# A change to a kernel

A Trainium2 kernel in raw Bass. Each change is traced through the code before it is run; then its result is given, and at the end why.

## The inputs

From the reference program:

~~~python
D_MODEL = 2048
BATCH = 1
SEQ = 256
DEPTH = 1
DEC_BATCH = 8
DEC_SEQ = 1
PAST_LEN = 256
PAGE_SIZE = 128
N_META = 16
SB_HEADS = 16
SB_HEAD_DIM = 64
D_ATTN = SB_HEADS * SB_HEAD_DIM
SB_SCALE = SB_HEAD_DIM ** -0.5
SB_BIAS_INIT = -7.0
Q_BLOCK = 128
D_CONV = D_MODEL // 2
CONV_WIDTH = 31
PEER_HEADS = 8
PEER_N_KEYS = 128
PEER_N_EXPERTS = PEER_N_KEYS * PEER_N_KEYS
PEER_QUERY_DIM = 256
PEER_HALF = PEER_QUERY_DIM // 2
PEER_TOPK = 16
PEER_TOKEN_CHUNK = 128
IN_COLS = 3 * D_ATTN + 2 * D_CONV + 2 * D_MODEL
SPLITS = (D_ATTN, 2 * D_ATTN, 3 * D_ATTN, 3 * D_ATTN + 2 * D_CONV, 3 * D_ATTN + 2 * D_CONV + D_MODEL)
RMS_EPS = 1e-6
LN_EPS = 1e-5
kernel_name = "hybrid_stickbreak_conformer_peer_step"
_drawn_inputs = setup_inputs
def setup_inputs(seed: int = 0) -> dict:
    key = jax.random.key(seed)
    ks = jax.random.split(key, 24)
    n_pages = PAST_LEN // PAGE_SIZE
    n_used = DEC_BATCH * n_pages
    n_pool = n_used + (n_used + 3) // 4
    f32 = jnp.float32
    def nrm(k, shape, scale):
        return jax.random.normal(k, shape, f32) * scale
    page_table = jax.random.permutation(ks[0], n_pool)[:n_used].reshape(DEC_BATCH, n_pages).astype(jnp.int32)
    return {
        'x_prompt': nrm(ks[1], (BATCH, SEQ, D_MODEL), 1.0),
        'x_sample': nrm(ks[2], (DEC_BATCH, DEC_SEQ, D_MODEL), 1.0),
        'cache_k': nrm(ks[3], (DEPTH, n_pool, PAGE_SIZE, SB_HEADS, SB_HEAD_DIM), 1.0),
        'cache_v': nrm(ks[4], (DEPTH, n_pool, PAGE_SIZE, SB_HEADS, SB_HEAD_DIM), 1.0),
        'state_conv': nrm(ks[5], (DEPTH, DEC_BATCH, CONV_WIDTH - 1, D_CONV), 0.5),
        'page_table': page_table,
        'meta_tokens': nrm(ks[6], (N_META, D_MODEL), 1.0),
        'norm_mix_g': 1.0 + nrm(ks[7], (DEPTH, D_MODEL), 0.02),
        'w_in': nrm(ks[8], (DEPTH, D_MODEL, IN_COLS), D_MODEL ** -0.5),
        'sb_bias': SB_BIAS_INIT + nrm(ks[22], (DEPTH, SB_HEADS), 0.1),
        'w_dw': nrm(ks[9], (DEPTH, CONV_WIDTH, D_CONV), CONV_WIDTH ** -0.5),
        'b_dw': nrm(ks[10], (DEPTH, D_CONV), 0.02),
        'conv_ln_g': 1.0 + nrm(ks[11], (DEPTH, D_CONV), 0.02),
        'conv_ln_b': nrm(ks[12], (DEPTH, D_CONV), 0.02),
        'w_branch_attn': nrm(ks[13], (DEPTH, D_ATTN, D_MODEL), D_ATTN ** -0.5),
        'w_branch_conv': nrm(ks[14], (DEPTH, D_CONV, D_MODEL), D_CONV ** -0.5),
        'w_out': nrm(ks[15], (DEPTH, D_MODEL, D_MODEL), D_MODEL ** -0.5),
        'norm_ffn_g': 1.0 + nrm(ks[16], (DEPTH, D_MODEL), 0.02),
        'w_query': nrm(ks[17], (DEPTH, D_MODEL, PEER_HEADS * PEER_QUERY_DIM), D_MODEL ** -0.5),
        'sub_keys': nrm(ks[18], (DEPTH, 2, PEER_N_KEYS, PEER_HALF), PEER_HALF ** -0.5),
        'expert_u': nrm(ks[19], (DEPTH, PEER_N_EXPERTS, D_MODEL), D_MODEL ** -0.5),
        'expert_v': nrm(ks[20], (DEPTH, PEER_N_EXPERTS, D_MODEL), 0.5 * PEER_HEADS ** -0.5),
        'norm_final_g': 1.0 + nrm(ks[21], (D_MODEL,), 0.02),
    }
def setup_inputs(seed=0):
    import zlib
    import numpy as np
    out = dict(_drawn_inputs(seed))
    spreads = {}
    factors = {'cache_k': 3.058,
     'cache_v': 2.873,
     'sb_bias': 8.0,
     'b_dw': 3.749,
     'conv_ln_g': 4.952,
     'conv_ln_b': 5.439,
     'w_branch_attn': 2.854,
     'norm_ffn_g': 4.301,
     'norm_final_g': 2.759}
    for name, (base, spread) in spreads.items():
        noise = np.random.default_rng([zlib.crc32(name.encode()), seed]).standard_normal(out[name].shape)
        drawn = base * np.exp(spread * noise) if base else spread * noise
        out[name] = __import__('jax').numpy.asarray(drawn.astype(out[name].dtype))
    for name, factor in factors.items():
        out[name] = (out[name] * factor).astype(out[name].dtype)
    return out
~~~

## The kernel

This version passes the check below. Parts that the changes do not touch are left out, as marked.

~~~python
from contextlib import ExitStack
import concourse.bass as bass
from concourse import mybir
F32 = mybir.dt.float32
F32R = mybir.dt.float32r
U32 = mybir.dt.uint32
I32 = mybir.dt.int32
ACT = mybir.ActivationFunctionType
ALU = mybir.AluOpType
AX_X = mybir.AxisListType.X
P = 128
D = 2048
KD = D // P
SEQ, DEC, META = 256, 8, 16
LIVE = SEQ + DEC
NT = LIVE + META
HEADS, HD = 16, 64
DA = HEADS * HD
KA = DA // P
DC = 1024
KC = DC // P
# ... lines 22 to 41 left out
TG = 32
# ... lines 43 to 55 left out
def program(nc, ctx, weights, xT, gains, u_tiles, expert_v, v_rows, cache_k, cache_v, stateT, page_table, sb_bias,
          w_dwT, conv_vecs, sub_keysT, yT, kvT, conv_p, conv_s):
    at = {}
    base = 16512
    def place(name, offset, shape, dt=F32):
        size = 4
        for n in shape[1:]:
            size *= n
        t = nc.alloc_sbuf_tensor_at(name, shape, dt, offset=base + offset)
        at[name] = -(-(offset + size) // 32) * 32
        return t
# ... lines 67 to 79 left out
    neg_tri = place("neg_tri", at["rows"], [P, P])
    neg_ones = place("neg_ones", at["neg_tri"], [P, P])
    mask = place("mask", at["neg_ones"], [P, P])
# ... lines 83 to 93 left out
    assert at["poff"] <= early
    X = 38400
    assert early <= X
# ... lines 97 to 101 left out
    attn = place("attn", at["yc"], [P, KA, LIVE])
    qkv = place("qkv", at["attn"], [P, 3 * KA, NT])
    work = place("work", at["qkv"], [P, 4, NT])
# ... lines 105 to 107 left out
    Z = at["tmp"]
    h = [place("h_hi", Z, [P, KD, NT], F32R), place("h_lo", Z + 17920, [P, KD, NT], F32R)]
    PADC = TAPS - 1
    cv = place("cv", at["h_lo"], [P, KC, PADC + META + SEQ])
    st = place("st", at["cv"], [P, KC * DEC * PADC + PADC])
    sg = place("sg", at["st"], [P, NT])
    stp = place("stp", at["sg"], [P, DEC, PADC])
    stn = place("stn", at["stp"], [P, KC, DEC])
    sqs = place("sqs", Z + 17920, [P, KD, NT])
    qb = [place("qb0", X, [P, DA]), place("qb1", X + 11 * 1056, [P, DA])]
    prod = place("prod", at["qb0"], [P, DA])
    q8 = place("q8", at["qb0"], [DEC, DA])
    zd = place("zd", X + 8 * 1056, [P, DEC, PAGES, HEADS])
    ed = place("ed", at["zd"], [P, DEC, PAGES, HEADS])
    sd = place("sd", at["ed"], [P, DEC, PAGES, HEADS])
    assert at["sd"] <= X + 11 * 1056 and at["qb1"] <= X + 16 * 1056
    ring = place("ring", X + 16 * 1056, [P, 4, DA])
    assert at["ring"] <= Y
    GH = 4
    ZW, ZM = GH * 384, 256
    z = place("z", Y, [P, ZW + ZM])
    e = place("e", at["z"], [P, ZW + ZM])
# ... lines 130 to 137 stand in the diff
    bm4 = place("bm4", at["m16"], [GH * META, HEADS // GH, GH])
    bm = place("bm", at["bm4"], [GH * META, HEADS // GH])
# ... lines 140 to 149 stand in the diff
    mx = [place("mx_hi", QK + 33792, [P, KD, LIVE], F32R), place("mx_lo", QK + 50688, [P, KD, LIVE], F32R)]
    t2 = place("t2", at["mx_lo"], [P, 2, LIVE])
    W2 = Y + 110592
    work2 = place("work2", W2, [P, 4, LIVE])
    acc2 = place("acc2", at["work2"], [P, LIVE])
    rstd2 = place("rstd2", at["acc2"], [P, LIVE])
    root2 = place("root2", at["rstd2"], [P, LIVE])
    tmp2 = place("tmp2", at["root2"], [P, LIVE])
    raw2 = [place("raw2_hi", QK, [P, KD, LIVE], F32R), place("raw2_lo", QK + 16896, [P, KD, LIVE], F32R)]
    W = place("W", Y, [P, NK, TD])
    cT = place("cT", at["W"], [P, 2, TD])
    wT = place("wT", at["cT"], [P, 2, TD], F32R)
    lhot = place("lhot", at["wT"], [P, 2, GT, NK], F32R)
    rhot = place("rhot", at["lhot"], [P, 2, GT, 2, NK], F32R)
    urg = place("urg", at["W"], [P, 2, 4, TD])
    gacc = place("gacc", at["urg"], [P, 2, HALF * P])
    gsel = place("gsel", Y, [P, 2, 2, PH * PK])
    scratch = place("scratch", Y, [P, NK * LIVE])
    assert at["gacc"] <= at["scratch"] and at["rhot"] <= at["scratch"]
# ... lines 169 to 189 left out
    assert offs[0] <= NK * LIVE
# ... lines 191 to 194 left out
    assert at["gidx"] <= 212800
# ... lines 196 to 198 left out
    assert at["whl1"] <= at["chosen"] and at["dist"] <= at["scratch"] + 8 * TT * PH * PK
# ... lines 200 to 202 left out
    assert at["half_sum"] <= at["fin_r"]
    gat = [place(f"gat{b}", at["fin_r"] + 4096 * b, [P, HALF * P]) for b in range(2)]
    assert at["gat1"] <= Y
    ps = ctx.enter_context(nc.psum_tensor("ps", [P, 8, 512], F32))
# ... lines 207 to 211 left out
    def sem(name):
        return ctx.enter_context(nc.semaphore(name))
# ... lines 214 to 231 left out
    def split_hi(act, q0, k):
        act.wait_ge(raw_in[k // 2 % RAW], 2 * q0 + 16 * (k // (2 * RAW)) + 16)
        act.wait_ge(mm_done, q0 + k + 1)
        nc.scalar.copy(hi[k % SPLIT][:], raw_quarter(k)).then_inc(hi_done, 1)
    def split_lo(dve, q0, k):
        dve.wait_ge(hi_done, q0 + k + 2 * RAW + 1)
        dve.wait_ge(mm_done, q0 + k + 1)
        nc.vector.tensor_tensor(lo[k % SPLIT][:], raw_quarter(k), hi[k % SPLIT][:].bitcast(F32),
                                ALU.subtract).then_inc(lo_done, 1)
# ... lines 241 to 257 left out
    def pe_pairs(pe, first, last, rhs, n):
        with pe.Fori(first, last) as i:
# ... lines 260 to 265 left out
    def act_pairs(act, first, last, even, odd):
        with act.Fori(first, last) as i:
# ... lines 268 to 306 left out
    def norm_hi_part(act, parts, slots, s, j, count, n):
        act.wait_ge(norm_ready, count + 1)
        nc.scalar.copy(parts[0][:, j, 0:n], slots[:, s, 0:n]).then_inc(norm_hi, 1)
    def norm_lo_part(dve, parts, slots, s, j, count, n):
        dve.wait_ge(norm_hi, count + 1)
        nc.vector.tensor_tensor(parts[1][:, j, 0:n], slots[:, s, 0:n], parts[0][:, j, 0:n].bitcast(F32),
                                ALU.subtract).then_inc(norm_lo, 1)
    def pe_tile_follow(pe, i, b, rhs, n, ready, count):
        for r in range(4):
            pe.wait_ge(ready, count + QT * (r + 1))
            quarter_products(pe, 8 * i, 4 * b + r, ps[:, b, 0:n], rhs, QT * r, n, r == 0, r == 3)
    x_in = [sem(f"x_in{c}") for c in range(4)]
    gain_in, vec_in, const_ready = sem("gain_in"), sem("vec_in"), sem("const_ready")
    raw_h_hi, raw_h_lo = sem("raw_h_hi"), sem("raw_h_lo")
    fill0, glu_done = sem("fill0"), sem("glu_done")
    x_sq, x_sum, st_free, st_new = sem("x_sq"), sem("x_sum"), sem("st_free"), sem("st_new")
    rows_ready, part_ready, out_done, kv_done = sem("rows_ready"), sem("part_ready"), sem("out_done"), sem("kv_done")
    conv_done, tap_done = sem("conv_done"), sem("tap_done")
    page_in = [sem(f"page_in{s}") for s in range(4)]
    page_used, zd_done, q_tr, q8_done = sem("page_used"), sem("zd_done"), sem("q_tr"), sem("q8_done")
    q_out_dram, pick_done, epad_zero = sem("q_out_dram"), sem("pick_done"), sem("epad_zero")
    qb_in = [sem("qb_in0"), sem("qb_in1")]
    vm_ready, dec_out = sem("vm_ready"), sem("dec_out")
    d_act, d_vec, d_pe, d_vec2 = sem("d_act"), sem("d_vec"), sem("d_pe"), sem("d_vec2")
    bd_made, bd_ready, at_hi, at_lo = sem("bd_made"), sem("bd_ready"), sem("at_hi"), sem("at_lo")
# ... lines 332 to 337 stand in the diff
    NG = HEADS // GH
    NP = DEC * PAGES
    NORM_AT = [1, 2, 3, 4, 5, 6, 8, 9, 10, 12, 13, 14, 16, 17, 19, 20]
    def norm_at(step):
        return NORM_AT.index(step) if step in NORM_AT else None
    GATE_TILES = 2 * (PAIR_IN - PAIR_GLU)
    PAIR_K = PAIR_Q + 1
    PAIR_SOFT = PAIR_K + DEC
    PAIR_PAGES = PAIR_SOFT + 2
    Z_AFTER = [-1, 7, 15, 23]
    T_AFTER = [4, 12, 20, 28]
    O_AFTER = [6, 14, 22, 30]
    TAPS_LEFT = KC * (TAPS - 1)
    def slot(i):
        return 2 * (i % 2) + i // 2
    def main_of(t, i):
        return t[:, 256 * slot(i):256 * slot(i) + 256]
    def last_of(t, i):
        return t[:, 1024 + P * slot(i):1024 + P * slot(i) + P]
    def main_bank(i):
        return ps[:, 2 + i % 2, 256 * (i // 2):256 * (i // 2) + 256]
    def last_bank(i):
        return ps[:, 4, P * slot(i):P * slot(i) + P]
    def taps_of(t):
        return range(TAPS_LEFT * t // GATE_TILES, TAPS_LEFT * (t + 1) // GATE_TILES)
    with nc.Block() as block:
        @block.sync
        def _(sp):
# ... lines 366 to 372 left out
            def stream(first, last):
                with sp.Fori(first, last) as i:
# ... lines 375 to 379 left out
            sp.dma_start(kvT.rearrange("(j p) t -> p j t", p=P), qkv[:, KA:3 * KA, :]).then_inc(kv_done, 16)
            stream(PAIR_V + 2, PAIR_GLU + 2)
            sp.wait_ge(conv_done, 3 * KC)
            sp.dma_start(conv_p.rearrange("(j p) t -> p j t", p=P), cv[:, :, META + SEQ:]).then_inc(kv_done, 16)
# ... lines 384 to 389 left out
        def _(pool):
# ... lines 391 to 396 left out
            nc.gpsimd.memset(neg_tri[:], -1.0).then_inc(const_ready, 1)
            nc.gpsimd.memset(mask[:], 1.0).then_inc(const_ready, 1)
            nc.gpsimd.memset(neg_ones[:], -1.0).then_inc(const_ready, 1)
# ... lines 400 to 405 left out
            nc.gpsimd.affine_select(out=neg_tri[:], in_=neg_tri[:], compare_op=ALU.is_ge, fill=0.0, base=0,
# ... lines 407 to 428 left out
            nc.gpsimd.memset(kvbd[:], 0.0).then_inc(bd_made, 1)
            nc.gpsimd.memset(selb[:], 0.0).then_inc(bd_made, 1)
            nc.gpsimd.memset(m16[:], 1.0).then_inc(bd_made, 1)
            nc.gpsimd.memset(z[:, ZW:ZW + ZM], 0.0).then_inc(bd_ready, 1)
            nc.gpsimd.memset(epad[:], 0.0).then_inc(epad_zero, 1)
            nc.gpsimd.affine_select(out=tri16[:].rearrange("p (a b) -> p a b", a=GH),
                                    in_=neg_tri[0:GH * META, 0:GH * META].rearrange("p (a b) -> p a b", a=GH),
                                    compare_op=ALU.is_ge, fill=0.0, base=META - 1, pattern=[[META, GH], [0, META]],
                                    channel_multiplier=-1).then_inc(bd_ready, 1)
            pool.wait_ge(bd_made, 3)
            nc.gpsimd.memset(selb[:, 3 * META:4 * META], -1.0).then_inc(bd_ready, 1)
            nc.gpsimd.affine_select(out=m16[:], in_=m16[:], compare_op=ALU.is_ge, fill=0.0, base=0,
                                    pattern=[[-META, GH]], channel_multiplier=1).then_inc(bd_made, 1)
            pool.wait_ge(bd_made, 4)
            nc.gpsimd.affine_select(out=m16[:], in_=m16[:], compare_op=ALU.is_ge, fill=0.0, base=META - 1,
                                    pattern=[[META, GH]], channel_multiplier=-1).then_inc(bd_ready, 1)
# ... lines 445 to 458 left out
            for r in range(2):
                for odd in range(2):
                    c = 2 * META * odd + META * r
                    pool.wait_ge(bd_ready, 4 + 2 * r + odd)
                    nc.gpsimd.tensor_copy(
                        kvbd[HD * r:HD * r + HD].rearrange("p (j o) c -> p j o c", o=2)[:, :, odd, c:c + META],
                        qkv[HD * r:HD * r + HD, KA:3 * KA].rearrange("p (j o) t -> p j o t", o=2)[:, :, odd, LIVE:NT])\
# ... lines 466 to 471 left out
            nc.gpsimd.tensor_copy(st[:, PADC:PADC + KC * DEC * PADC].rearrange("p (q t) -> p q t", t=PADC)[:, :, 0],
                                  stn[:].rearrange("p j b -> p (j b)")).then_inc(st_new, 1)
        @block.scalar
        def _(act):
# ... lines 476 to 489 left out
            def copy_out(b):
                def f(i):
                    nc.scalar.copy(qkv[:, 2 * i + b, :], ps[:, b, 0:NT]).then_inc(tile_free[b], 1)
# ... lines 493 to 496 left out
            def gate_out(i, b):
                nc.scalar.copy(gates[:, 2 * (i - PAIR_GLU) + b, :], ps[:, b, 0:LIVE]).then_inc(tile_free[b], 1)
            def hi_one(t, r):
                split_hi(act, 8 * (PAIR_GLU + t // 2), 4 * (t % 2) + AHEAD + r)
            def out(t):
                tile_done(act, PAIR_GLU + t // 2, t % 2)
                gate_out(PAIR_GLU + t // 2, t % 2)
            def gate_tile(t):
                for r in range(4):
                    hi_one(t, r)
                out(t)
            def keep_z(g):
                act.wait_ge(z_ready, 2 * (g + 1))
                for i in (0, 2, 1, 3):
                    nc.scalar.activation(main_of(z, i), main_bank(i), ACT.Identity,
                                         bias=bias[:, GH * g + i:GH * g + i + 1]).then_inc(z_kept, 1)
                act.wait_ge(last_ready, 2 * (g + 1))
                for i in (0, 2, 1, 3):
                    nc.scalar.activation(last_of(z, i), last_bank(i), ACT.Identity,
                                         bias=bias[:, GH * g + i:GH * g + i + 1]).then_inc(z_kept, 1)
# ... lines 517 to 566 left out
                                [:, :, c, :, HEADS * c:HEADS * c + HEADS],
                                zd[:].rearrange("p (S c w) g h -> p S c (w g) h", S=2, c=2)[:, :, c],
                                ACT.Exp).then_inc(d_act, 1)
            for g in range(NG):
                t = Z_AFTER[g] + 1
                hi_one(t, 0)
                keep_z(g)
                hi_one(t, 1)
                abs_z(g)
                for r in (2, 3):
                    hi_one(t, r)
                hi_one(t + 1, 0)
                out(t)
                exp_z(g)
                for r in (1, 2, 3):
                    hi_one(t + 1, r)
                hi_one(t + 2, 0)
                out(t + 1)
                ln_z(g)
# ... lines 586 to 592 stand in the diff
                for r in (1, 2, 3):
                    hi_one(t + 5, r)
                out(t + 5)
                if g == NG - 1:
                    act.wait_ge(z_ready, 2 * NG)
                    act.wait_ge(last_ready, 2 * NG)
                    act.wait_ge(zm_ready, NG)
                    act.wait_ge(o_done, 3)
                    act.wait_ge(d_vec, 3)
                    nc.scalar.copy(at_p[0][:, 0:KA // 2], attn[:, 0:KA // 2]).then_inc(at_hi, 1)
                gate_tile(t + 6)
                gate_tile(t + 7)
        @block.tensor
        def _(pe):
            pe.sem_inc(o_done, 1)
            pe.sem_inc(mm_done, SPLIT)
            pe.wait_ge(fill0, 3)
            for _ in range(5):
# ... lines 611 to 626 left out
            for j in range(KA):
                m = pe.transpose(ps[0:DEC, 2 + j // 4, P * (j % 4):P * (j % 4) + P], qkv[:, j, SEQ:LIVE], ident[:])
# ... lines 629 to 631 left out
            def gate_tile(t):
                pe.wait_ge(tile_free[t % 2], PAIR_GLU + t // 2 + 1)
                pe_tile(pe, PAIR_GLU + t // 2, t % 2, h, LIVE)
            def head(g, i):
                r, j = HD * (i % 2), 2 * g + i // 2
                return qkv[r:r + HD, j], qkv[r:r + HD, KA + j]
            def values(g):
                pe.wait_ge(o_done, g + 1)
                for blk in range(2):
                    for j in range(2):
                        m = pe.transpose(ps[:, 5, P * (2 * blk + j):P * (2 * blk + j) + P], qkv[:, 2 * KA + 2 * g + j, P * blk:P * blk + P],
                                         ident[:])
                m.then_inc(vt_ready, 1)
                for j in range(2):
                    pe.transpose(ps[0:GH * META, 7, ZM + P * j:ZM + P * j + P], kvbd[:, KA + 2 * g + j, :],
                                 ident[:])
            def scores(g):
                for i in range(GH):
                    q, k = head(g, i)
                    m = pe.matmul(main_bank(i), k[:, 0:P], q[:, 0:SEQ], start=True, stop=True)
                    if i >= 2:
                        m.then_inc(z_ready, 1)
                for r in range(2):
                    if r:
                        pe.wait_ge(last_ready, 2 * g + 1)
                    for i in (r, 2 + r):
                        q, k = head(g, i)
                        m = pe.matmul(last_bank(i), k[:, P:SEQ], q[:, P:SEQ], start=True, stop=True)
                    m.then_inc(last_ready, 1)
                for j in range(2):
                    m = pe.matmul(ps[0:GH * META, 7, 0:ZM], kvbd[:, 2 * g + j, :], qkv[:, 2 * g + j, 0:SEQ],
# ... lines 663 to 682 stand in the diff
                pe.wait_ge(a_ready, g + 1)
                for j in range(2):
                    pe.matmul(ps[:, 6, 256 * j:256 * j + 256], vb[:, j, :], e[0:GH * META, ZW:], start=True,
                              stop=False, skip_group_check=True)
                    for r in range(2):
                        i = 2 * j + r
                        o = ps[HD * r:HD * r + HD, 6, 256 * j:256 * j + 256]
                        pe.matmul(o, vn[:, 0, j, HD * r:HD * r + HD], main_of(e, i), start=False,
                                  stop=False, skip_group_check=True)
                        m = pe.matmul(o[:, P:256], vn[:, 1, j, HD * r:HD * r + HD], last_of(e, i),
                                      start=False, stop=True, skip_group_check=True)
                m.then_inc(o_ready, 1)
            def suffix_decode():
                pe.wait_ge(d_vec, 2)
                pe.matmul(ps[:, 6, 0:256], neg_tri[:], sd[:], start=True, stop=False)
                pe.matmul(ps[:, 6, 0:256].rearrange("p (b g h) -> p b g h", b=DEC, g=PAGES)[:, :, 0, :], neg_ones[:],
                          sd[:, :, 1, :], start=False, stop=True).then_inc(d_pe, 1)
            def page_outputs(q):
# ... lines 701 to 708 left out
            def pick_heads(S):
                pe.wait_ge(vm_ready, S + 1)
                for j in range(KA):
# ... lines 712 to 730 left out
            for t in range(GATE_TILES):
                gate_tile(t)
                if t in T_AFTER:
                    suffix_sums(T_AFTER.index(t))
                if t in O_AFTER:
                    if t == O_AFTER[0]:
                        pe.wait_ge(d_vec, 3)
                    outputs(O_AFTER.index(t))
                if t in Z_AFTER:
                    values(Z_AFTER.index(t))
                    scores(Z_AFTER.index(t))
        @block.vector
        def _(dve):
# ... lines 744 to 746 left out
            for c in range(4):
                dve.wait_ge(x_in[c], 16)
                for j in range(QT * c, QT * c + QT):
                    dve.wait_ge(raw_h_hi, j + 1)
                    nc.vector.scalar_tensor_tensor(out=h2[1][:, j, :], in0=x[:, j, 0:LIVE], scalar=gain[:, 0, j:j + 1],
                                                   in1=h2[0][:, j, :].bitcast(F32), op0=ALU.mult,
                                                   op1=ALU.subtract).then_inc(raw_h_lo, 1)
                if c < AHEAD:
                    split_lo(dve, 0, c)
            def q_out(t):
                tile_done(dve, t // 2, t % 2)
                bank = t if t < 4 else t % 2
                nc.vector.scalar_tensor_tensor(out=qkv[:, t, 0:LIVE], in0=ps[:, bank, 0:LIVE], scalar=HD ** -0.5,
# ... lines 760 to 784 left out
                            dve.wait_ge(norm_lo, j - 3)
                            dve.wait_ge(norm_hi, j - 3)
                        norm_scaled(x, work, j % 4, j, 0, rstd, NT)
                    j = norm_at(step - 2)
                    if j is not None:
                        norm_lo_part(dve, h, work, j % 4, j, j, NT)
                if t > 1:
                    q_out(t)
            dve.wait_ge(vec_in, 16 * 5)
            dve.wait_ge(part_ready, 1)
            vchain(nc.vector.tensor_copy(page_f[:], pages[:]))
            vwait(dve)
            nc.vector.tensor_scalar(rows[:], page_f[:], float(P), part[:, 0:1], ALU.mult,
                                    ALU.add).then_inc(rows_ready, 1)
            four(split_lo, dve, PAIR_Q, 0)
            dve.wait_ge(q_tr, 1)
            nc.vector.tensor_copy(q8[:], ps[0:DEC, 2:4, :].rearrange("p a b -> p (a b)")).then_inc(q8_done, 1)
            four(split_lo, dve, PAIR_Q, 1)
            dve.wait_ge(const_ready, 10 + KC)
            nc.vector.tensor_reduce(heads8[:].rearrange("p w g c -> p (w g c)"),
                                    ident[:].rearrange("p (b h) -> p b h", h=HEADS), AX_X, ALU.add)\
                .then_inc(pick_done, 1)
            nc.vector.tensor_reduce(mk16[:], ident[:].rearrange("p (b h) -> p h b", h=HEADS), AX_X, ALU.add)\
                .then_inc(pick_done, 1)
            dve.wait_ge(pick_done, 2)
            nc.vector.tensor_tensor(sel[:], heads8[:, :, 0, :].rearrange("p w c -> p c w"),
                                    heads8[:, :, 1, :].rearrange("p w c -> p c w"), ALU.add).then_inc(pick_done, 2)
            def page_products(b, g):
                dve.wait_ge(page_in[2 * (b % 2) + g], 16 * (b // 2) + 16)
                dve.wait_ge(qb_in[b % 2], 16 * (b // 2) + 16)
                if 2 * b + g:
                    dve.wait_ge(zd_done, 2 * b + g)
                nc.vector.tensor_tensor(prod[:], ring[:, 2 * (b % 2) + g, :], qb[b % 2][:], ALU.mult)\
                    .then_inc(page_used, 1)
            def page_sums(b, g):
                dve.wait_ge(page_used, 2 * b + g + 1)
                nc.vector.tensor_reduce(zd[:, b, g, :], prod[:].rearrange("p (h d) -> p h d", h=HEADS), AX_X,
                                        ALU.add).then_inc(zd_done, 1)
            def page_heads(S):
                dve.wait_ge(page_used, NP + 8 * S + 8)
                nc.vector.tensor_tensor(vm[S][:].rearrange("p (h d) -> p h d", h=HEADS),
                                        ps[:, 2 + 2 * S:4 + 2 * S, :].rearrange("p a (h d) -> p (a h) d", d=HD),
                                        spread(mk16[:], 2, HD), ALU.mult).then_inc(vm_ready, 1)
            def glu_out(c):
# ... lines 829 to 831 left out
                nc.vector.tensor_tensor(cv[:, c, PADC + META:], ps[:, 1, 0:SEQ], sg[:, 0:SEQ], ALU.mult)\
                    .then_inc(conv_done, 1)
                nc.vector.tensor_tensor(cv[:, c, PADC:PADC + META], ps[:, 1, LIVE:NT], sg[:, LIVE:NT], ALU.mult)\
                    .then_inc(conv_done, 1)
                nc.vector.tensor_tensor(stn[:, c, :], ps[:, 1, SEQ:LIVE], sg[:, SEQ:LIVE], ALU.mult)\
# ... lines 837 to 840 left out
            def first_tap(c):
                nc.vector.tensor_scalar(yc[:, c, 0:SEQ], cv[:, c, META:META + SEQ], dw[:, c, 0:1],
                                        cvec[:, 0, c:c + 1], ALU.mult, ALU.add).then_inc(tap_done, 1)
            dve.wait_ge(const_ready, 10 + KC)
            for i in range(PAIR_K, PAIR_GLU):
                b = i - PAIR_K
                for k in range(8):
                    split_lo(dve, 8 * i, AHEAD + k)
                    if b < DEC and k % 4 == 1:
                        page_products(b, k // 4)
                    if b < DEC and k % 4 == 3:
                        page_sums(b, k // 4)
                    if i == PAIR_SOFT and k == 0:
                        dve.wait_ge(zd_done, NP)
                        vchain(nc.vector.tensor_tensor(zd[:], zd[:], spread(spread(bias[:], 1, PAGES), 1, DEC),
                                                       ALU.add))
                        vwait(dve)
                        nc.vector.tensor_scalar(sd[:], zd[:], 0.0, None, ALU.max).then_inc(d_vec, 1)
                    if i == PAIR_SOFT + 1 and k == 0:
                        dve.wait_ge(d_act, 3)
                        dve.wait_ge(d_vec, 1)
# ... lines 862 to 867 stand in the diff
                        vchain(nc.vector.tensor_reduce(bm[:], bm4[:], AX_X, ALU.add))
                    if i == PAIR_PAGES and k == 1:
                        dve.wait_ge(d_pe, 1)
                        nc.vector.tensor_tensor(zd[:].rearrange("p b g h -> p (b g h)"), ps[:, 6, 0:256],
                                                zd[:].rearrange("p b g h -> p (b g h)"), ALU.add).then_inc(d_vec2, 1)
                    if i == PAIR_PAGES + 3 and k == 1:
                        page_heads(0)
                    if i == PAIR_PAGES + 4 and k == 3:
                        page_heads(1)
                    if i > PAIR_V and k == 5:
                        first_tap(i - 1 - PAIR_V)
                if i >= PAIR_V:
                    glu_out(i - PAIR_V)
            def tap(j, k):
                return nc.vector.scalar_tensor_tensor(out=yc[:, j, 0:SEQ], in0=cv[:, j, k + META:k + META + SEQ],
                                                      scalar=dw[:, j, k:k + 1], in1=yc[:, j, 0:SEQ],
                                                      op0=ALU.mult, op1=ALU.add)
            def one_tap(o):
                dve.wait_ge(tap_done, o + 1)
                tap(o % KC, 1 + o // KC).then_inc(tap_done, 1)
            def lo_one(t, r):
                split_lo(dve, 8 * (PAIR_GLU + t // 2), 4 * (t % 2) + AHEAD + r)
            def tap_tile(t):
                taps = taps_of(t)
                for r in range(4):
                    lo_one(t, r)
                    for o in taps[len(taps) * r // 4:len(taps) * (r + 1) // 4]:
                        one_tap(o)
# ... lines 896 to 902 left out
            def state_newest():
                dve.sem_inc(st_free, 1)
                for j in range(KC):
                    vchain(nc.vector.scalar_tensor_tensor(out=yc[:, j, SEQ:LIVE], in0=stn[:, j, :],
                                                          scalar=dw[:, j, PADC:TAPS], in1=yc[:, j, SEQ:LIVE],
                                                          op0=ALU.mult, op1=ALU.add))
                vwait(dve)
                vchain(nc.vector.tensor_tensor(yc[:, :, SEQ:LIVE], yc[:, :, SEQ:LIVE], spread(cvec[:, 0, :], 2, DEC),
                                               ALU.add))
            def keep_values(g):
                dve.wait_ge(vt_ready, g + 1)
                nc.vector.tensor_copy(vn[:].rearrange("p a j n -> p (a j n)"), ps[:, 5, :]).then_inc(vn_ready, 1)
                dve.wait_ge(zm_ready, g + 1)
                nc.vector.tensor_scalar(z[0:GH * META, ZW:], ps[0:GH * META, 7, 0:ZM], bm[:, g:g + 1], None,
                                        ALU.add).then_inc(z_masked, 1)
                nc.vector.tensor_copy(vb[:].rearrange("p j n -> p (j n)"), ps[0:GH * META, 7, ZM:2 * ZM])\
                    .then_inc(vn_ready, 1)
            def mask_z(g):
                for n, c in ((GH, z[:, 0:1024].rearrange("p (i c) -> p i c", i=GH)[:, :, 0:P]),
                             (2 * GH, z[:, 1024:ZW].rearrange("p (i c) -> p i c", i=GH))):
                    dve.wait_ge(z_kept, 2 * GH * g + n)
# ... lines 924 to 931 stand in the diff
                nc.vector.tensor_tensor(zh, ps[:, 2:5, :], zh, ALU.add).then_inc(t_added, 1)
                dve.wait_ge(tm_ready, g + 1)
                nc.vector.tensor_tensor(z[0:GH * META, ZW:], ps[0:GH * META, 7, 0:ZM], z[0:GH * META, ZW:],
                                        ALU.add).then_inc(t_added, 1)
            def keep_outputs(g):
                dve.wait_ge(o_ready, g + 1)
                nc.vector.tensor_copy(attn[:, 2 * g:2 * g + 2, 0:SEQ],
                                      ps[:, 6, :].rearrange("p (j t) -> p j t", j=2)).then_inc(o_done, 1)
            first_tap(KC - 1)
            dve.wait_ge(dec_out, 2)
            nc.vector.tensor_copy(attn[:, :, SEQ:LIVE], ps[:, 6, 0:KA * DEC].rearrange("p (j b) -> p j b", j=KA))\
                .then_inc(d_vec, 1)
            for t in range(GATE_TILES):
                taps = list(taps_of(t))
                if t - 1 in T_AFTER:
                    g = T_AFTER.index(t - 1)
                    lo_one(t, 0)
                    for o in taps[0:2]:
                        one_tap(o)
                    add_sums(g)
                    for r in (1, 2, 3):
                        lo_one(t, r)
                        for o in taps[2 * r:2 * r + 2]:
                            one_tap(o)
                elif t - 1 in Z_AFTER or t - 1 in O_AFTER:
                    lo_one(t, 0)
                    for o in taps[0:3]:
                        one_tap(o)
                    if t - 1 in O_AFTER:
                        keep_outputs(O_AFTER.index(t - 1))
                    if t - 1 in Z_AFTER:
                        g = Z_AFTER.index(t - 1)
                        keep_values(g)
                        mask_z(g)
                    lo_one(t, 1)
                    for o in taps[3:4]:
                        one_tap(o)
                    lo_one(t, 2)
                    for o in taps[4:len(taps) // 2 + 2]:
                        one_tap(o)
                    lo_one(t, 3)
                    for o in taps[len(taps) // 2 + 2:]:
                        one_tap(o)
                elif t - 3 in Z_AFTER:
                    g = Z_AFTER.index(t - 3)
                    for r in range(4):
                        lo_one(t, r)
                        for o in taps[2 * r:2 * r + 2]:
# ... lines 980 to 985 stand in the diff
                    state_conv(range(2 * (t - 2), 2 * (t - 1)))
                if t == 6:
                    state_newest()
                if t == GATE_TILES - 3:
                    dve.wait_ge(at_hi, 1)
                    nc.vector.tensor_tensor(at_p[1][:, 0:KA // 2], attn[:, 0:KA // 2],
                                            at_p[0][:, 0:KA // 2].bitcast(F32), ALU.subtract).then_inc(at_lo, 1)
    cv_hi, cv_lo = sem("cv_hi"), sem("cv_lo")
    sig_done, x_back = sem("sig_done"), sem("x_back")
    mean_step, mu_ready, cen_done, nrm_done = sem("mean_step"), sem("mu_ready"), sem("cen_done"), sem("nrm_done")
    silu_done, t1_done, mixed_done, mx_hi = sem("silu_done"), sem("t1_done"), sem("mixed_done"), sem("mx_hi")
    mx_lo, x2_done, spill_done, acc_zero = sem("mx_lo"), sem("x2_done"), sem("spill_done"), sem("acc_zero")
    raw2_hi, raw2_lo, pool_go = sem("raw2_hi"), sem("raw2_lo"), sem("pool_go")
    sk_in, sc_ready, sc_done, zero_done = sem("sk_in"), sem("sc_ready"), sem("sc_done"), sem("zero_done")
    half_scores = sem("half_scores")
    PAIR_CV = PAIR_IN + 4
    SIG = 4
    with nc.Block() as block:
        @block.sync
        def _(sp):
            sp.dma_start(x[:], xT).then_inc(x_back, 16)
            def stream(first, last):
                with sp.Fori(first, last) as i:
# ... lines 1009 to 1041 left out
        def _(act):
            js = slice(KA // 2, KA)
            nc.scalar.copy(at_p[0][:, js], attn[:, js]).then_inc(at_hi, 1)
# ... lines 1045 to 1048 left out
            for m in range(32):
# ... lines 1050 to 1067 left out
                if m in (23, 25):
                    js = slice(KC // 2 * ((m - 23) // 2), KC // 2 * ((m - 23) // 2 + 1))
                    act.wait_ge(silu_done, KC)
                    nc.scalar.copy(cv_p[0][:, js], yc[:, js]).then_inc(cv_hi, 1)
            with act.Fori(PAIR_CV, PAIR_BR) as i:
                for b in range(2):
# ... lines 1074 to 1076 left out
                    nc.scalar.copy(mx[0][:, bass.ds(2 * n, 2), :], gates[:, bass.ds(2 * n, 2), :]).then_inc(mx_hi, 1)
# ... lines 1078 to 1155 left out
        def _(dve):
            js = slice(KA // 2, KA)
            dve.wait_ge(at_hi, 2)
            nc.vector.tensor_tensor(at_p[1][:, js], attn[:, js], at_p[0][:, js].bitcast(F32),
                                    ALU.subtract).then_inc(at_lo, 1)
            for m in range(32):
# ... lines 1162 to 1175 left out
                if m in (24, 26):
                    js = slice(KC // 2 * ((m - 24) // 2), KC // 2 * ((m - 24) // 2 + 1))
                    dve.wait_ge(cv_hi, (m - 24) // 2 + 1)
                    nc.vector.tensor_tensor(cv_p[1][:, js], yc[:, js], cv_p[0][:, js].bitcast(F32),
                                            ALU.subtract).then_inc(cv_lo, 1)
# ... lines 1181 to 1189 left out
            with dve.Fori(PAIR_CV, PAIR_BR) as i:
                for b in range(2):
# ... lines 1192 to 1201 left out
                    nc.vector.tensor_tensor(mx[1][:, bass.ds(2 * n, 2), :], gates[:, bass.ds(2 * n, 2), :],
                                            mx[0][:, bass.ds(2 * n, 2), :].bitcast(F32), ALU.subtract)\
                        .then_inc(mx_lo, 2)
            dve.wait_ge(x_back, 16)
            with dve.Fori(PAIR_BR, PAIR_OUT) as i:
                for b in range(2):
# ... lines 1208 to 1216 left out
                    nc.vector.scalar_tensor_tensor(out=raw2[1][:, t, :], in0=x[:, t, 0:LIVE],
                                                   scalar=gain[:, 1, bass.ds(t, 1)],
                                                   in1=raw2[0][:, t, :].bitcast(F32), op0=ALU.mult,
                                                   op1=ALU.subtract).then_inc(raw2_lo, 1)
# ... lines 1221 to 1280 left out
    assert PAIR_G + GP + 1 <= PAIR_U and HEAD_SPLITS % 4 == 0 and GROUPS == 2 * GP
    def bank(j):
        return (j + 2) % 8
    def gather_rows(n):
        index = gidx[:, 1 + n // TG, n % TG:n % TG + 1]
        nc.gpsimd.indirect_dma_start(gat[n % 2][:], None, v_rows,
                                     bass.IndirectOffsetOnAxis(ap=index, axis=0)).then_inc(gat_in[n % 2], 16)
    def halves(eng, w_part, split, between, after_pass):
        def half(p, i, k, last=2):
            c = NK * p + 8 * i + k
            w_part(c + 1, p, i, k + 1)
            for r in range(last):
                split(eng, C0 * 2 + 2 * (c - k), 2 * k + AHEAD + r)
            between(p, i, k)
        for p in range(2):
# ... lines 1296 to 1309 left out
            for i in range(LATE, NK // 8):
                for k in range(8):
                    if p == 0 or i < NK // 8 - 1 or k < 6:
                        half(p, i, k)
                    elif k == 6:
# ... lines 1315 to 1319 left out
    with nc.Block() as block:
        @block.sync
        def _(sp):
            def u_tiles_in(first, last):
                with sp.Fori(first, last) as i:
# ... lines 1325 to 1351 left out
            def stream(first, last):
                with sp.Fori(first, last) as i:
# ... lines 1354 to 1415 left out
        def _(act):
# ... lines 1417 to 1431 left out
            def w_part(c, p, i, k):
# ... lines 1433 to 1435 left out
                nc.scalar.copy(whl[k % 2][:, 0], W[:, chunk(i, k), :]).then_inc(whi_done, 1)
            act_pairs(act, PAIR_QRY, PAIR_R, lambda i: gelu(i, 0), lambda i: gelu(i, 1))
            for i in (PAIR_R, PAIR_R + 1):
                for k in range(8):
# ... lines 1440 to 1445 left out
                    if i == PAIR_R + 1 and k in ACT_AT:
                        make(ACT_AT.index(k), ACT_AT.index(k))
# ... lines 1448 to 1450 left out
            with act.Fori(0, GP - 1) as p:
                i = p + PAIR_G
                for k in range(8):
                    split_hi(act, 8 * i, AHEAD + k)
                    if k in ACT_AT:
                        make(2 * p + 2 + ACT_AT.index(k), ACT_AT.index(k))
# ... lines 1457 to 1468 left out
            def after_pass(p):
                if p == 0:
                    act.wait_ge(mm_done, 2 * C0 + 2 * NK + SPLIT)
                    for n, m in enumerate((1, 0, 3, 2)):
                        if n % 2:
                            act.wait_ge(acc_hi, m + 1)
                        nc.scalar.copy(half_sum[:, 2 * m:2 * m + 2, :],
# ... lines 1476 to 1484 left out
        def _(dve):
# ... lines 1486 to 1558 left out
            assert seen["split"] <= 8 * DEC_PAIRS
# ... lines 1560 to 1563 left out
            with dve.Fori(0, PH // 2) as pair:
# ... lines 1565 to 1574 left out
                assert seen["split"] == 2 * HEAD_SPLITS and seen["steps"] == 2 * STEPS, (seen, STEPS)
            sc = chosen[:, 2]
            def soft_first():
                nc.vector.tensor_copy(sums[:, 0], sc[:, :, :, 0]).then_inc(soft, 1)
                dve.wait_ge(soft, 1)
                nc.vector.tensor_tensor(sc, sc, spread(sums[:, 0], 3, PK), ALU.subtract).then_inc(soft, 1)
# ... lines 1581 to 1587 left out
            def transposed():
# ... lines 1589 to 1593 left out
                nc.vector.tensor_tensor(wT[:, 1], ps[:, 4, 0:TD], wT[:, 0].bitcast(F32), ALU.subtract).then_inc(ch_done, 1)
# ... lines 1595 to 1641 left out
            def w_part(c, p, i, k):
                dve.wait_ge(whi_done, c + 1)
                dve.wait_ge(mm_done, 2 * C0 + 2 * c + 2)
                nc.vector.tensor_tensor(whl[k % 2][:, 1], W[:, chunk(i, k), :], whl[k % 2][:, 0].bitcast(F32),
                                        ALU.subtract).then_inc(wlo_done, 1)
# ... lines 1647 to 1652 left out
            def between(p, i, k):
# ... lines 1654 to 1668 left out
                elif p == 0:
                    if loaded[0] and k % 4 == 2:
                        add_rows(0, 2 * (i - FIRST) + k // 4, 2 * (i - FIRST) + k // 4, k // 4, i - FIRST)
                elif isinstance(i, int) and i == 0 and k % 2:
# ... lines 1673 to 1677 left out
                elif k % 4 == 2:
# ... lines 1679 to 1700 left out
            for i in (PAIR_R, PAIR_R + 1):
                for k in range(8):
# ... lines 1703 to 1711 left out
                    if i == PAIR_R + 1 and k in DVE_AT:
                        make(DVE_AT.index(k), DVE_AT.index(k))
            dve.wait_ge(sel_out, SEL)
            with dve.Fori(0, GP - 1) as p:
                i = p + PAIR_G
                for k in range(8):
                    split_lo(dve, 8 * i, AHEAD + k)
                    if k in DVE_AT:
                        b = DVE_AT.index(k)
                        keep(2 * p + b, b)
                        make(2 * p + 2 + b, b)
            for i in range(PAIR_G + GP - 1, PAIR_U):
                for k in range(8):
                    split_lo(dve, 8 * i, AHEAD + k)
                    if i == PAIR_G + GP - 1 and k in DVE_AT:
                        keep(2 * GP - 2 + DVE_AT.index(k), DVE_AT.index(k))
# ... lines 1728 to 1807 left out
def build(nc, arrays):
# ... lines 1809 to 1818 left out
    values.insert(order.index("expert_v") + 1, rows)
    trunk(nc, *values)
def kernel(**inputs):
# ... lines 1822 to 1833 left out
    order = list(range(3 * KA))
    for c in range(KC):
        order += [3 * KA + KC + c, 3 * KA + c]
    order += list(range(3 * KA + 2 * KC, T_IN))
# ... lines 1838 to 1867 left out
~~~

## The check

Each version is built for the chip and then run in the instruction-level simulator with its race detector on. The run must end, and the outputs must be finite and agree with the reference within bounds. A version can fail by a data race, a semaphore race, a deadlock, NaN or inf, wrong values, a read of memory that it has not written, or a refusal by the build. The simulator fills memory that was never written with NaN and refuses most reads of bytes that still belong to an earlier tile. The race detector takes semaphore waits and drains, with what follows from them, as order. Queue order serves between TensorE's matmuls and transposes, except in the row-tile case below; on another engine it does not order a compute instruction's write after an earlier compute instruction's read, whatever the distance. It also counts as data races, when nothing orders them, two engines on one PSUM bank and 32-partition quadrant, reads included; two matmuls from different row tiles of one tiling mode into one bank and quadrant; and two Pool instructions in which different Q7 cores both read or both write the same 16 partitions, the cores being counted from each operand's start partition. A wait on an engine's compute instruction covers its earlier compute instructions. Most reads of SBUF or PSUM bytes last written under another tensor's name are refused, padding included.

## Change 1, to the kernel above

~~~diff
--- before.py
+++ after.py
@@ -130,8 +130,8 @@
     vn = place("vn", at["e"], [P, 2, 2, P])
     vb = place("vb", at["vn"], [GH * META, 2, P])
     assert at["vb"] <= at["x"]
-    sp_ = place("sp_", at["stn"], [P, ZW + ZM])
-    kvbd = place("kvbd", at["sp_"], [P, 2 * KA, GH * META])
+    sp_hi = place("sp_hi", at["stn"], [P, ZW + ZM], F32R)
+    kvbd = place("kvbd", at["sp_hi"], [P, 2 * KA, GH * META])
     selb = place("selb", at["kvbd"], [P, 7 * META])
     tri16 = place("tri16", at["selb"], [GH * META, GH * META])
     m16 = place("m16", at["tri16"], [GH * META, GH])
@@ -140,10 +140,16 @@
     heads8 = place("heads8", at["bm"], [P, 2, 2, 2])
     sel = place("sel", at["heads8"], [P, 2, 2])
     mk16 = place("mk16", at["sel"], [P, HEADS])
-    assert at["mk16"] <= 212800
+    neg_tri_r = place("neg_tri_r", at["mk16"], [P, P], F32R)
+    neg_ones_r = place("neg_ones_r", at["neg_tri_r"], [P, P], F32R)
+    selb_r = place("selb_r", at["neg_ones_r"], [P, 7 * META], F32R)
+    tri16_r = place("tri16_r", at["selb_r"], [GH * META, GH * META], F32R)
+    assert at["tri16_r"] <= 212800
+    sp_lo = place("sp_lo", at["qkv"], [P, ZW + ZM], F32R)
+    assert at["sp_lo"] <= Z
     epad = place("epad", at["stn"], [P, DEC * PAGES, 32])
     vm = [place("vm0", at["epad"], [P, DA]), place("vm1", at["z"], [P, DA])]
-    assert at["vm0"] <= at["sp_"] and at["vm1"] <= at["e"]
+    assert at["vm0"] <= at["sp_hi"] and at["vm1"] <= at["e"]
     QK = at["attn"]
     at_p = [place("at_hi", QK, [P, KA, LIVE], F32R), place("at_lo", QK + 8448, [P, KA, LIVE], F32R)]
     cv_p = [place("cv_hi", QK + 16896, [P, KC, LIVE], F32R), place("cv_lo", QK + 25344, [P, KC, LIVE], F32R)]
@@ -332,6 +338,7 @@
     vt_ready, vn_ready, z_ready, zm_ready = sem("vt_ready"), sem("vn_ready"), sem("z_ready"), sem("zm_ready")
     last_ready = sem("last_ready")
     z_kept, z_masked, abs_done, e_done = sem("z_kept"), sem("z_masked"), sem("abs_done"), sem("e_done")
+    sp_parts = sem("sp_parts")
     ln_done, sp_ready, t_ready, tm_ready = sem("ln_done"), sem("sp_ready"), sem("t_ready"), sem("tm_ready")
     t_added, a_ready, o_ready, o_done = sem("t_added"), sem("a_ready"), sem("o_ready"), sem("o_done")
     act_go, pe_go, dve_go = sem("act_go"), sem("pe_go"), sem("dve_go")
@@ -586,7 +593,13 @@
                 for r in (1, 2, 3):
                     hi_one(t + 2, r)
                 out(t + 2)
-                gate_tile(t + 3)
+                hi_one(t + 3, 0)
+                hi_one(t + 3, 1)
+                act.wait_ge(sp_ready, g + 1)
+                nc.scalar.copy(sp_hi[:], e[:]).then_inc(sp_parts, 1)
+                hi_one(t + 3, 2)
+                hi_one(t + 3, 3)
+                out(t + 3)
                 gate_tile(t + 4)
                 hi_one(t + 5, 0)
                 exp_t(g)
@@ -663,20 +676,30 @@
                                   start=j == 0, stop=j == 1)
                 m.then_inc(zm_ready, 1)
             def suffix_sums(g):
-                pe.wait_ge(sp_ready, g + 1)
-                for i in range(GH):
-                    a, b, o = main_of(sp_, i), last_of(sp_, i), main_bank(i)
-                    pe.matmul(o, neg_tri[:], a, start=True, stop=False)
-                    pe.matmul(o[:, P:256], neg_ones[:], b, start=False, stop=True)
-                    m = pe.matmul(last_bank(i), neg_tri[:], b, start=True, stop=True)
+                parts = sp_hi, sp_lo
+                pe.wait_ge(sp_parts, 2 * (g + 1))
+                for b in range(2):
+                    o = ps[:, 2 + b, :]
+                    last = o.rearrange("p (i c) -> p i c", i=2)[:, :, P:256]
+                    for n in range(2):
+                        pe.matmul(o, neg_tri_r[:], parts[n][:, 512 * b:512 * b + 512], start=n == 0, stop=False)
+                    for n in range(2):
+                        pe.matmul(last, neg_ones_r[:],
+                                  parts[n][:, 1024 + 256 * b:1280 + 256 * b].rearrange("p (i c) -> p i c", i=2),
+                                  start=False, stop=n == 1)
+                for n in range(2):
+                    m = pe.matmul(ps[:, 4, :], neg_tri_r[:], parts[n][:, 1024:ZW], start=n == 0, stop=n == 1)
                 m.then_inc(t_ready, 1)
                 o = ps[0:GH * META, 7, 0:ZM]
-                pe.matmul(o, tri16[:], sp_[0:GH * META, ZW:], start=True, stop=False)
+                for n in range(2):
+                    pe.matmul(o, tri16_r[:], parts[n][0:GH * META, ZW:], start=n == 0, stop=False)
                 for i in range(GH):
-                    mine = selb[:, META * (3 - i):META * (7 - i)]
-                    pe.matmul(o, mine, main_of(sp_, i), start=False, stop=False)
-                    m = pe.matmul(o[:, P:256], mine, last_of(sp_, i), start=False,
-                                  stop=i == GH - 1)
+                    mine = selb_r[:, META * (3 - i):META * (7 - i)]
+                    for n in range(2):
+                        pe.matmul(o, mine, main_of(parts[n], i), start=False, stop=False)
+                    for n in range(2):
+                        m = pe.matmul(o[:, P:256], mine, last_of(parts[n], i), start=False,
+                                      stop=i == GH - 1 and n == 1)
                 m.then_inc(tm_ready, 1)
             def outputs(g):
                 pe.wait_ge(vn_ready, 2 * (g + 1))
@@ -862,6 +885,10 @@
                         nc.vector.tensor_tensor(sd[:], sd[:], ed[:], ALU.add).then_inc(d_vec, 1)
                     if i == PAIR_SOFT + 1 and k == 4:
                         dve.wait_ge(bd_ready, 4)
+                        nc.vector.tensor_copy(neg_tri_r[:], neg_tri[:])
+                        nc.vector.tensor_copy(neg_ones_r[:], neg_ones[:])
+                        nc.vector.tensor_copy(selb_r[:], selb[:])
+                        nc.vector.tensor_copy(tri16_r[:], tri16[:])
                         vchain(nc.vector.tensor_tensor(bm4[:], bias[0:GH * META].rearrange("p (g i) -> p g i", i=GH),
                                                        spread(m16[:], 1, NG), ALU.mult))
                         vwait(dve)
@@ -924,8 +951,11 @@
                     nc.vector.tensor_tensor(c, c, spread(pen[:], 1, GH), ALU.add).then_inc(z_masked, 1)
             def softplus(g):
                 dve.wait_ge(ln_done, g + 1)
-                nc.vector.scalar_tensor_tensor(out=sp_[:], in0=z[:], scalar=0.0, in1=e[:], op0=ALU.max,
+                nc.vector.scalar_tensor_tensor(out=e[:], in0=z[:], scalar=0.0, in1=e[:], op0=ALU.max,
                                                op1=ALU.add).then_inc(sp_ready, 1)
+            def softplus_lo(g):
+                dve.wait_ge(sp_parts, 2 * g + 1)
+                nc.vector.tensor_tensor(sp_lo[:], e[:], sp_hi[:].bitcast(F32), ALU.subtract).then_inc(sp_parts, 1)
             def add_sums(g):
                 zh = z[:, 0:ZW].rearrange("p (i c) -> p i c", i=3)
                 dve.wait_ge(t_ready, g + 1)
@@ -980,6 +1010,14 @@
                             one_tap(o)
                         if r == 2:
                             softplus(g)
+                elif t - 4 in Z_AFTER:
+                    g = Z_AFTER.index(t - 4)
+                    for r in range(4):
+                        lo_one(t, r)
+                        for o in taps[2 * r:2 * r + 2]:
+                            one_tap(o)
+                        if r == 2:
+                            softplus_lo(g)
                 else:
                     tap_tile(t)
                 if 2 <= t < 6:
~~~

### Trace

1. Hunks in order.
- Placement: `sp_` becomes `sp_hi` (F32R) at `at["stn"]`, same shape `[P, ZW + ZM]`; `kvbd` follows as before.
- New F32R tiles `neg_tri_r`, `neg_ones_r`, `selb_r`, `tri16_r` after `mk16`; new `sp_lo` at `at["qkv"]`, where `work` also starts; asserts moved.
- New semaphore `sp_parts`.
- ScalarE: `gate_tile(t + 3)` is opened up; a wait on `sp_ready` and a copy `e` to `sp_hi` go between `hi_one(t + 3, 1)` and `hi_one(t + 3, 2)`.
- TensorE `suffix_sums`: waits on `sp_parts`; whole-bank matmuls into banks 2, 3, 4 and into bank 7 over both parts, with F32R constants.
- VectorE: four copies into the `_r` constants; `softplus` writes `e` in place; new `softplus_lo`, called at `t - 4 in Z_AFTER`, r == 2.

2. Space. ZW + ZM = 1536 + 256 = 1792 floats = 7168 bytes. The new constants add 512 + 512 + 448 + 256 = 1728 bytes. The total against 212800 cannot be formed, since the lines fixing `Y` and `x` are left out. `work` is 4 × 280 × 4 = 4480 bytes, so `sp_lo` runs 2688 bytes past it into the tiles of lines 105 to 107, which are left out; `Z = at["tmp"]` ends them. With NT-wide tiles of 1120 bytes, three are needed to hold the assert; the unseen lines decide it.

3. Is `sp_lo` written over live bytes of `work`? VectorE writes `work` in `norm_scaled` and reads it in `norm_lo_part`, ScalarE in `norm_hi_part`, before `norm_hi` fires. `norm_lo_part` waits on `norm_hi`, and all of this lies before the PAIR_K loop. Between it and tile 3 stand `vchain`/`vwait` pairs and `dve.wait_ge(tap_done, o + 1)`, waits on later VectorE instructions, which cover the earlier ones. The second block uses `work2`. `sp_lo` is written whole under its own name before any read.

4. Count of `sp_parts`. Group 0: ScalarE copy makes 1, `softplus_lo(0)` waits `>= 1` and makes 2, TensorE waits `>= 2`. Group 1: copy makes 3, wait `>= 3`, 4, wait `>= 4`. Group 3: 7, 8, wait `>= 8`. Can `>= 2` be met by the copy of group 1 instead? That copy waits `sp_ready >= 2`, from `softplus(1)`, which waits `ln_done >= 2`; that needs `keep_z(1)`, hence `scores(1)` at tile 7, which follows `suffix_sums(0)` at tile 4 on TensorE, behind its `sp_parts >= 2` wait. The increments are totally ordered.

5. Is there a cycle? For g = 0, ScalarE has t = 0, so the copy sits in tile 3. VectorE: `t - 3 in Z_AFTER` gives tiles 2, 10, 18, 26 for `softplus`; `t - 4` gives 3, 11, 19, 27 for `softplus_lo`. Does an earlier branch take these? t − 1 = 2, 10, 18, 26 is in none of T_AFTER, Z_AFTER, O_AFTER, and t − 3 = 0, 8, 16, 24 is not in Z_AFTER. ScalarE's wait in tile 3 needs VectorE past `lo_one(2, 2)`, which needs `hi_one(2, 2)`, already issued, and `ln_z(0)`, issued in tile 2. `softplus_lo(0)` comes after `lo_one(3, 2)`, needing `hi_one(3, 2)`, which ScalarE issues right after the copy. TensorE waits after `gate_tile(4)`; the splits run AHEAD of the products, so VectorE in tile 3 needs only `mm_done` counts from earlier products. The other groups shift by 8 tiles. All waits point backwards.

6. The in-place `softplus`. It reads `z` and `e` and writes `e` after `ln_done >= g + 1`, which covers `abs_z`, `exp_z`, `ln_z`. The ScalarE copy reads `e` after `sp_ready`. `softplus_lo` reads `e` on the same engine that wrote it: it waits `sp_parts >= 2g + 1`, the copy, which waited `sp_ready >= g + 1`, so the write is complete.

7. Does `exp_t(g)` overwrite `e` under these two readers? Its body is left out. It consumes what `add_sums` produces with `t_added`; `add_sums` waits `t_ready >= g + 1`, raised after `sp_parts >= 2(g + 1)`, which follows both reads. Through that chain the readers of `e` finish first. `outputs(g)` reads `e` after `a_ready`, unchanged.

8. Overwrite of `sp_hi` and `sp_lo` in group g + 1 against TensorE reads in group g. The copy waits `sp_ready >= g + 2`; `softplus(g + 1)` at tile 10 follows `add_sums(g)` at tile 5, which waited `tm_ready >= g + 1`, attached to the last matmul. That also orders `softplus_lo(g + 1)`. VectorE's own read of `sp_hi` in `softplus_lo(g)` is covered because TensorE waited on its increment before `tm_ready`.

9. First write of `sp_hi`, which aliases `epad` and `vm0`, now from ScalarE. It follows `sp_ready >= 1`, raised by the instruction that formerly wrote those bytes; VectorE passed `dve.wait_ge(dec_out, 2)` before tile 0, so the decode readers are behind it.

10. The four constant copies carry no increment. Are sources written? `bd_ready >= 4`: the `z` memset, `tri16` select, `selb` memset and `m16` select give 4; `tri16` and both `selb` memsets precede the fourth, and a wait covers earlier Pool compute instructions, including the `neg_tri` select and `neg_ones` memset. Pool's own `wait_ge(bd_ready, 4 + ...)` keeps later increments behind. All 64 partitions of `tri16` and all 112 columns of `selb` are written. Are the copies done before TensorE reads them? The next line is `vchain(...)` then `vwait(dve)`, and `sp_parts >= 2` comes from a later VectorE instruction. Values 0 and −1 are exact. TensorE's read of `neg_tri` in `suffix_decode` is a read of SBUF beside a read.

11. Column mapping. `slot` gives i = 0, 1, 2, 3 → 0, 2, 1, 3. Bank 2 holds heads 0 and 2 at columns 0 and 256, matching slots 0 and 1, `z` columns 0:512; bank 3 holds heads 1 and 3, columns 512:1024. Last blocks for b = 0 are 1024:1280 (slots 0, 1), for b = 1 are 1280:1536 (slots 2, 3), added onto columns 128:256 and 384:512 of each bank. Bank 4 takes 1024:1536 in slot order. This agrees with `zh` in `add_sums`.

12. Accumulation flags. The Trainium skill, "PSUM — Partial Sum Buffer", states that a first matmul clears the written bits of the whole bank on its quadrants, and warns against two open groups per bank. Here each of banks 2, 3, 4 has one `start=True` writing all 512 columns, the limit for one matmul, and the rest accumulate on set bits. Bank 7: `start` at n = 0 writes 64 partitions × 256 columns, clearing bits only, so the `vb` half keeps its data; `mine` is 128 × 64 and accumulates there. Both operands of every new matmul are F32R, outputs start at partition 0, free sizes are 512, 256 or 128. The `last` output is a strided 3-D view with `stop` on half the columns; the Trainium skill does not say what a group check allows.

13. Bank ordering and precision. The removed `sp_ready` wait is implied by `sp_parts`, so `keep_z`'s reads of banks 2 to 4 and `keep_values`' reads of bank 7 precede the writes. hi + lo rebuilds the softplus value, the constants are exact, and `z` stays intact for `add_sums`.

14. Weighing. No printed line yields a race, cycle or misplaced column. Open points are the two space asserts and the strided F32R output, neither decidable from the printed lines. The riskiest new access is the in-place `e` read by two engines before `exp_t`; `pe.wait_ge(sp_parts, 2 * (g + 1))` with `t_ready` closes it. The forecast is a pass.

Verdict before the run: it passes the check (chance of passing: 70 in 100).

### Result

The version passed the check. It also gave the right result on a Trainium2 chip.

## Why change 1 passed

A near version failed with a data race:

~~~text
RaceCondition: Single-core race (core 0)
READ(selb_115) without proper synchronization with prior op WRITE(selb_115) which is Pool instruction #33, but this READ is only synchronized with Pool instructions through #27.
Prior Instruction I-474 :  PL Memset out=[dt.float32@selb_115_set:[[112, 128], [1, 112]]] mode=Const constant=0  update:S[bd_made]++1
Current Instruction I-5624 : DVE TensorCopy out=[dt.float32r@selb_r_125_set:[[112, 128], [1, 112]]] in=[dt.float32@selb_115_set:[[112, 128], [1, 112]]] 
~~~

From that version to this one:

~~~diff
--- before.py
+++ after.py
@@ -828,8 +828,4 @@
                                     ident[:].rearrange("p (b h) -> p b h", h=HEADS), AX_X, ALU.add)\
                 .then_inc(pick_done, 1)
-            nc.vector.tensor_copy(neg_tri_r[:], neg_tri[:])
-            nc.vector.tensor_copy(neg_ones_r[:], neg_ones[:])
-            nc.vector.tensor_copy(selb_r[:], selb[:])
-            nc.vector.tensor_copy(tri16_r[:], tri16[:])
             nc.vector.tensor_reduce(mk16[:], ident[:].rearrange("p (b h) -> p h b", h=HEADS), AX_X, ALU.add)\
                 .then_inc(pick_done, 1)
@@ -890,4 +886,8 @@
                     if i == PAIR_SOFT + 1 and k == 4:
                         dve.wait_ge(bd_ready, 4)
+                        nc.vector.tensor_copy(neg_tri_r[:], neg_tri[:])
+                        nc.vector.tensor_copy(neg_ones_r[:], neg_ones[:])
+                        nc.vector.tensor_copy(selb_r[:], selb[:])
+                        nc.vector.tensor_copy(tri16_r[:], tri16[:])
                         vchain(nc.vector.tensor_tensor(bm4[:], bias[0:GH * META].rearrange("p (g i) -> p g i", i=GH),
                                                        spread(m16[:], 1, NG), ALU.mult))
~~~

The most fragile new accesses are the four VectorE copies into `neg_tri_r`, `neg_ones_r`, `selb_r` and `tri16_r`. Their sources are written by GpSimd and the copies carry no wait of their own. The rule comes from the check's statement: only semaphore waits and drains, with what follows from them, order two engines, and a wait on an engine's compute instruction covers its earlier compute instructions.

Here the copies stand behind `dve.wait_ge(bd_ready, 4)`. The four increments come from the `z` memset, the `tri16` select, `memset(selb[:, 3 * META:4 * META], -1.0)` and the last `m16` select. `memset(selb[:], 0.0)` is issued before all four, and `pool.wait_ge(bd_made, 3)` puts the second `selb` write after it.

The near version had the copies after `dve.wait_ge(const_ready, 10 + KC)`, which does not reach the `bd_made` memsets. The message names the pair: I-5624, the copy of `selb` into `selb_r`, against I-474, the `selb` memset that raises `bd_made`. That memset is Pool instruction #33, while the read was synchronized only through #27. The `tri16` copy beside it was unordered too, since the `tri16` select is issued after that memset; the message reports only the `selb` pair.

On the reading side, `vwait(dve)` and `pe.wait_ge(sp_parts, 2 * (g + 1))` rest on later VectorE instructions, so the copies finish before `suffix_sums`.

The trace in hindsight. The forecast was right. Step 10 decided it, counting the four `bd_ready` increments ahead of the copies; steps 4 and 8 closed `sp_parts` and buffer reuse. Step 14 ranked the in-place `e` as riskiest, whereas the near version broke at the constant copies. Steps 2 (space asserts), 3 (the part of `sp_lo` beyond `work`, 2688 bytes), 5 (`AHEAD`, `mm_done` counts), 7 (body of `exp_t`) and 9 (`dec_out` producers) rested on left-out lines. The pass settles both asserts, the strided `last` output and the order of `exp_t` for the check; the chip run gave right values.

To carry over. When a change adds VectorE copies of constants that GpSimd builds, check that the wait standing before each copy is met only by an increment on a GpSimd compute instruction at or after the last GpSimd write of that source, or that a drain or other waits order the copy after that write. A wait on an earlier batch of constants does not cover later memsets.
